# A change to a kernel

A Trainium2 kernel in Tile. Each change is traced through the code before it is run; then its result is given, and at the end why.

## The inputs

From the reference program:

~~~python
D_MODEL = 1024
BATCH = 1
SEQ = 256
DEPTH = 1
GRID_W = 64
CTX_LEN = 256
HEAD_DIM = 64
EPS = 1e-6
ATTN_HEADS = 8
ATTN_KV_HEADS = 2
ATTN_GROUP = ATTN_HEADS // ATTN_KV_HEADS
ATTN_WIDTH = ATTN_HEADS * HEAD_DIM
ATTN_KV_WIDTH = ATTN_KV_HEADS * HEAD_DIM
Q_BLOCK = 128
ROPE_THETA = 10000.0
HYENA_WIDTH = 256
HYENA_ORDER = 2
HYENA_SHORT = 3
HYENA_BANDS = 16
HYENA_POS_DIM = 1 + 2 * HYENA_BANDS
HYENA_FILTER_HIDDEN = 64
HYENA_DECAY_TARGET = 1e-2
HYENA_FAST_DECAY = 0.3
HYENA_SLOW_DECAY = 1.5
RWKV_HEADS = 4
RWKV_WIDTH = RWKV_HEADS * HEAD_DIM
RWKV_DECAY_RANK = 64
RWKV_ICLR_RANK = 64
RWKV_GATE_RANK = 128
RWKV_GN_EPS = 64e-5
RWKV_SPLITS = (RWKV_WIDTH, RWKV_WIDTH, RWKV_WIDTH, 2 * RWKV_DECAY_RANK, 2 * RWKV_ICLR_RANK, RWKV_GATE_RANK)
RWKV_PROJ = 3 * RWKV_WIDTH + 2 * RWKV_DECAY_RANK + 2 * RWKV_ICLR_RANK + RWKV_GATE_RANK
LRU_WIDTH = 256
LRU_BLOCKS = 4
LRU_BLOCK = LRU_WIDTH // LRU_BLOCKS
LRU_CONV = 4
LRU_C = 8.0
N_BRANCH = 4
N_GROUPS = 4
~~~

The reference program's inputs, by name, type and shape:

~~~text
x: float32 [1, 256, 1024]
c: float32 [1, 1024]
ctx: float32 [1, 256, 1024]
c_ctx: float32 [1024]
ada_w: float32 [1, 1024, 6144]
ada_b: float32 [1, 6144]
w_in: float32 [1, 1024, 7296]
q_norm: float32 [1, 64]
k_norm: float32 [1, 64]
hy_conv_w: float32 [1, 3, 768]
hy_conv_b: float32 [1, 768]
hy_f1: float32 [1, 33, 64]
hy_fb1: float32 [1, 64]
hy_f2: float32 [1, 64, 64]
hy_fb2: float32 [1, 64]
hy_f3: float32 [1, 64, 1024]
hy_skip: float32 [1, 2, 256]
rw_mu: float32 [1, 2, 1152]
rw_w0: float32 [1, 2, 256]
rw_w2: float32 [1, 2, 64, 256]
rw_a0: float32 [1, 2, 256]
rw_a2: float32 [1, 2, 64, 256]
rw_g2: float32 [1, 128, 256]
rw_k_k: float32 [1, 256]
rw_k_a: float32 [1, 256]
rw_r_k: float32 [1, 4, 64]
rw_ln_w: float32 [1, 256]
rw_ln_b: float32 [1, 256]
lru_conv_w: float32 [1, 4, 256]
lru_conv_b: float32 [1, 256]
lru_wa: float32 [1, 2, 4, 64, 64]
lru_ba: float32 [1, 2, 256]
lru_wx: float32 [1, 2, 4, 64, 64]
lru_bx: float32 [1, 2, 256]
lru_lambda: float32 [1, 2, 256]
w_br_attn: float32 [1, 512, 1024]
w_br_hyena: float32 [1, 256, 1024]
w_br_rwkv: float32 [1, 256, 1024]
w_br_lru: float32 [1, 256, 1024]
w_out: float32 [1, 1024, 1024]
moe_w_grp: float32 [1, 1024, 4]
moe_b_grp: float32 [1, 4]
moe_w_rt: float32 [1, 1024, 16]
moe_b_rt: float32 [1, 16]
moe_w1: float32 [1, 16, 1024, 512]
moe_w3: float32 [1, 16, 1024, 512]
moe_w2: float32 [1, 16, 512, 1024]
~~~

## The kernel

This version passes the check below. Parts that the changes do not touch are left out, as marked.

~~~python
import math
from contextlib import ExitStack
import numpy as np
import concourse.bass as bass
import concourse.tile as tile
from concourse import mybir
from concourse._compat import with_exitstack
F32 = mybir.dt.float32
F32R = mybir.dt.float32r
I32 = mybir.dt.int32
AF = mybir.ActivationFunctionType
ALU = mybir.AluOpType
AX = mybir.AxisListType
PSUM = bass.MemoryType.PSUM
D = 1024
S = 256
EPS = 1e-6
NE = 16
NSTAT = 2
RANK = [(1, 0, 128), (3, 0, 128), (5, 0, 96), (0, 0, 64), (0, 64, 64), (4, 0, 64), (4, 64, 64), (6, 0, 64),
        (6, 64, 64), (5, 96, 32), (2, 0, 32), (2, 32, 32), (2, 64, 32), (2, 96, 32)]
NGRP = NSTAT + 1 + max(g for g, _, _ in RANK)
assert len(RANK) == NE - NSTAT
NGRP += NGRP % 2
_PV = {}
def _pv_layout():
    off = 0
    for name, n in (
        ("c", 8), ("cc", 8), ("ada_b", 48), ("q_norm", 1), ("k_norm", 1),
        ("hcw", 18), ("hcb", 6), ("fb1", 1), ("fb2", 1), ("skip", 4),
        ("mu", 18), ("w0", 4), ("a0", 4), ("k_k", 2), ("k_a", 2), ("r_k", 2),
        ("ln_w", 2), ("ln_b", 2), ("lcw", 8), ("lcb", 2), ("lba", 4), ("lbx", 4), ("lam", 4),
    ):
        _PV[name] = (off, n)
        off += n
    return off
_NPV = _pv_layout()
def _cols(v):
    return np.ascontiguousarray(v.reshape(-1, 128).T)
def _pack_params(i):
    z = np.zeros(64, np.float32)
    parts = [
        _cols(i["c"]), _cols(i["c_ctx"]), _cols(i["ada_b"]),
        _cols(np.concatenate([i["q_norm"].ravel()] * 2)), _cols(np.concatenate([i["k_norm"].ravel()] * 2)),
        _cols(i["hy_conv_w"]), _cols(i["hy_conv_b"]),
        _cols(np.concatenate([z, i["hy_fb1"].ravel()])), _cols(np.concatenate([i["hy_fb2"].ravel(), z])),
        _cols(i["hy_skip"]), _cols(i["rw_mu"]), _cols(i["rw_w0"]), _cols(i["rw_a0"]),
        _cols(i["rw_k_k"]), _cols(i["rw_k_a"]), _cols(i["rw_r_k"]), _cols(i["rw_ln_w"]), _cols(i["rw_ln_b"]),
        _cols(i["lru_conv_w"]), _cols(i["lru_conv_b"]), _cols(i["lru_ba"]), _cols(i["lru_bx"]), _cols(i["lru_lambda"]),
    ]
    return np.ascontiguousarray(np.concatenate(parts, axis=1), dtype=np.float32)
_CN = {}
_CN_OFF = [0]
def _consts():
    outs = ([], [], [])
    def add(name, a, g=0):
        a = np.asarray(a, np.float32)
        if a.shape[0] < 128:
            a = np.concatenate([a, np.zeros((128 - a.shape[0],) + a.shape[1:], np.float32)])
        a = a.reshape(128, -1)
        _CN[name] = (sum(b.shape[1] for b in outs[g]), a.shape[1])
        outs[g].append(a)
    def add2(name, a):
        add(name, a, 1)
    def add3(name, a):
        add(name, a, 2)
# ... lines 67 to 75 left out
    _FEAT = np.ascontiguousarray(feat.T, dtype=np.float32)
# ... lines 77 to 110 left out
    tt = np.arange(64)
# ... lines 112 to 137 left out
_CONST, _CONSTH, _CONSTL = _consts()
T_Q, T_K, T_V, T_HY, T_R, T_RK, T_RV, T_W1, T_A1, T_G1, T_LG, T_LX, T_GT = (
    0, 4, 5, 6, 12, 14, 16, 18, 19, 20, 21, 23, 25)
def _tile_w_in(w):
    w = w.reshape(D, 7296)
    q = w[:, :512].reshape(D, 2, 4, 64).transpose(0, 2, 1, 3).reshape(D, 512)
    w = np.concatenate([q, w[:, 512:]], 1)
    return np.ascontiguousarray(w.reshape(8, 128, 57, 128).transpose(2, 1, 0, 3).reshape(57, 128, 1024))
def _tile_ada(w):
    return np.ascontiguousarray(w.reshape(8, 128, 12, 512).transpose(2, 1, 0, 3).reshape(12, 128, 4096))
def _blockdiag(i):
    out = np.zeros((128, 2, 2, 2, 128), np.float32)
    for a, name in enumerate(("lru_wa", "lru_wx")):
        w = i[name].reshape(2, 4, 64, 64)
        for d in range(2):
            for n in range(4):
                h = n % 2
                out[h * 64:h * 64 + 64, a, d, n // 2, h * 64:h * 64 + 64] = w[d, n]
    return out.reshape(128, 1024)
def _attn_rows(w):
    return np.ascontiguousarray(w.reshape(2, 4, 64, D).transpose(1, 0, 2, 3).reshape(512, D))
def _filter_pack(i):
    out = np.zeros((128, 1024), np.float32)
    out[:64] = i["hy_f3"].reshape(64, 1024)
    out[64:97, :256] = _FEAT
    out[64:97, 256:320] = i["hy_f1"].reshape(33, 64)
    out[64:128, 320:384] = i["hy_f2"].reshape(64, 64)
    return out
# ... lines 166 to 183 left out
class _Slots:
    def __init__(self, tc):
        self.tc = tc
        self.tag_of = {}
        self.last = {}
    def tile(self, pool, shape, dt, name, tag=None, bufs=1):
        tag = tag or name
        t = pool.tile(shape, dt, name=name, tag=tag, bufs=bufs)
        self.tag_of[t.tensor.name] = (pool.name, tag)
        return t
    def note(self, o, ins):
        n = getattr(getattr(o, "tensor", None), "name", None)
        key = self.tag_of.pop(n, None)
        if key is None:
            return
        if key in self.last:
            self.tc.add_manual_dep(ins.ins, self.last[key].ins.name, mybir.DependencyInfo(
                mybir.DependencyClass.NoSync, mybir.DependencyReason.SCHED_ONLY), reason="slots in order")
        self.last[key] = ins
class _Eng:
    def __init__(self, eng, slots):
        self._e, self._s = eng, slots
    def __getattr__(self, n):
        f = getattr(self._e, n)
        def g(*a, **k):
            r = f(*a, **k)
            self._s.note(k["out"] if "out" in k else a[0], r)
            if k.get("accum_out") is not None:
                self._s.note(k["accum_out"], r)
            return r
        return g
def body(ctx, tc, I, out, dbg=None, upto=None):
    nc = tc.nc
    P = 128
    dbg = dbg or {}
    slots = _Slots(tc)
    V, A, G, T, SP = (_Eng(e, slots) for e in (nc.vector, nc.scalar, nc.gpsimd, nc.tensor, nc.sync))
    mul, add, sub = ALU.mult, ALU.add, ALU.subtract
    def tap(name, ap):
        if name in dbg:
            nc.sync.dma_start(dbg[name], ap)
    def pool(name, stack, side="left", space=None):
        k = {"space": space} if space else {"side": side}
        return stack.enter_context(tc.tile_pool(name=name, bufs=1, **k))
    cp = pool("const", ctx)
    sy, sw, smix, sps = (ctx.enter_context(ExitStack()) for _ in range(4))
    keep = pool("keep", ctx)
    yp = pool("branches", sy)
    wp = pool("wstream", sw)
    mp = pool("mix", smix, side="right")
    ps = pool("psum", sps, space=PSUM)
    RAW, HI = 2, 3
    MA, MB = 7, 4
    B2, B4, O2, O4 = 13, 6, 6, 2
    def alloc(pool_, shape, tag, bufs, dt=F32):
        def f(name, dt=dt):
            return slots.tile(pool_, [P] + shape, dt, name, tag, bufs)
        return f
    b2, b4, b8 = alloc(mp, [512], "b2", B2), alloc(mp, [32, 32], "b4", B4), alloc(mp, [32, 64], "b8", 2)
    o2, o4 = alloc(mp, [512], "o2", O2), alloc(mp, [1024], "o4", O4)
    pj_, mm_, mo_ = alloc(ps, [512], "pj", 2), alloc(ps, [512], "mm", 4), alloc(ps, [512], "mo", 2)
    def pj():
        return pj_("pj")
    def mm():
        return mm_("mm")
    def mo():
        return mo_("mo")
    def act(o, i, f=AF.Copy, **k):
        A.activation(out=o, in_=i, func=f, **k)
    def stt(o, a, s, b, op0=mul, op1=add, eng=V):
        eng.scalar_tensor_tensor(out=o, in0=a, scalar=s, in1=b, op0=op0, op1=op1)
    def ts(o, a, s1, s2=None, op0=mul, op1=add, eng=V):
        if s2 is None:
            eng.tensor_scalar(out=o, in0=a, scalar1=s1, scalar2=None, op0=op0)
        else:
            eng.tensor_scalar(out=o, in0=a, scalar1=s1, scalar2=s2, op0=op0, op1=op1)
    def tt(o, a, b, op=mul, eng=V):
        eng.tensor_tensor(out=o, in0=a, in1=b, op=op)
    def cpy(o, i):
        V.tensor_copy(out=o, in_=i)
    def red(o, i, op=add):
        V.tensor_reduce(out=o, in_=i, axis=AX.X, op=op)
    def mmul(o, l, r, start=True, stop=True, shared=False):
        T.matmul(out=o, lhsT=l, rhs=r, start=start, stop=stop, skip_group_check=shared)
    def small(name, shape, bufs=1, p_=cp, dt=F32):
        return slots.tile(p_, [P] + shape, dt, name, name, bufs)
    NCA = 258
# ... lines 271 to 274 left out
    xin = slots.tile(mp, [P, 4, D], F32, "xin", "b16", 1)
    A.dma_start(xin[:, 0:2], I["ctx"].rearrange("(a p) d -> p a d", p=P))
    A.dma_start(xin[:, 2:4], I["x"].rearrange("(a p) d -> p a d", p=P))
    A.dma_start(cst[:, NCA:], I["cst"][:, NCA:])
    def pc(name):
        o, n = _PV[name]
        return pv[:, o:o + n]
    def cn(name):
        o, n = _CN[name]
        return cst[:, o:o + n]
    ident = cn("ident")
    def tr(o, i):
        T.transpose(out=o, in_=i, identity=ident[:i.shape[0], :i.shape[0]])
    def rsqrt(y, x, tag=""):
        t = small("rsq" + tag, [16], 1)[:, :x.free_size()]
        V.tensor_scalar(out=t.bitcast(I32), in0=x.bitcast(I32), scalar1=1, scalar2=None, op0=ALU.arith_shift_right)
        ts(y.bitcast(I32), t.bitcast(I32), -1.0, float(0x5f3759df))
        for _ in range(3):
            stt(t, y, -0.5, y, mul, mul)
            tt(t, t, x)
            stt(y, t, 1.5, y, add, mul)
    def head_rsqrt(sqs, scale, eps, n, psa, big, tag):
        na = n // 128
        nt = len(sqs)
        pn = psa()
        for i, sq in enumerate(sqs):
# ... lines 301 to 329 left out
    def rawt(more=False):
        if more and extra:
            return extra[0]("raw2")
        return slots.tile(wp, [P, 1024], F32, "raw", "raw", RAW)
# ... lines 334 to 350 left out
    def row(v):
        return rowB[v // 2][:, v % 2]
    def ada_rows():
        for q in range(2):
            rowB[q] = slots.tile(keep, [P, 2, D], F32, f"rowB{q}", f"h0{q}", 1)
# ... lines 356 to 371 left out
    def ada_step(n=1):
        for _ in range(n):
            next(rows_left, None)
# ... lines 375 to 386 left out
    hcx = [[slots.tile(wp if s_ else keep, [P, 8, 256], F32R, f"h{s_}{q}", f"h{s_}{q}", 1) for q in range(2)] for s_ in range(2)]
# ... lines 388 to 398 left out
    def split(w, hf):
        hi = slots.tile(wp, [P, 512], F32R, "whi", "whi", HI)
        lo = slots.tile(wp, [P, 512], F32R, "wlo", "wlo", HI)
        w = w[:, hf * 512:hf * 512 + 512]
        act(hi, w)
        cnt[0] += 1
        tt(lo, w, hi.bitcast(F32), sub, eng=G if cnt[0] % 3 else V)
        return hi, lo
    def proj(tile_i, both):
        w = rawt(True)
        SP.dma_start(w, I["w_in"][tile_i])
        p = pj()
        for hf in range(2):
            hi, lo = split(w, hf)
            for s_ in ((0, 1) if both else (1,)):
                o = p[:, s_ * 256:(s_ + 1) * 256] if both else p[:, 0:256]
                for jj in range(4):
                    j = 4 * hf + jj
                    ws = slice(jj * 128, (jj + 1) * 128)
                    mmul(o, hi[:, ws], hcx[s_][0][:, j], j == 0 and s_ == (0 if both else 1), False, both)
                    mmul(o, hi[:, ws], hcx[s_][1][:, j], False, False, both)
                    mmul(o, lo[:, ws], hcx[s_][0][:, j], False, j == 7, both)
        return p if both else p[:, 0:256]
# ... lines 422 to 425 left out
    def shift_mix(o, p, m, n):
        o3 = o.rearrange("p (n t) -> p n t", n=n)
        p3 = p.rearrange("p (n t) -> p n t", n=n)
        act(o, p, AF.Copy, scale=muc[:, m:m + 1])
        stt(o3[:, :, 1:], p3[:, :, :-1], mu[:, m:m + 1], o3[:, :, 1:])
        stt(o3[:, :, :-1], p3[:, :, 1:], mu[:, 9 + m:10 + m], o3[:, :, :-1])
    rwa = b2("rwa")
    rw2, ra2 = rwa[:, :256], rwa[:, 256:]
    rg2 = slots.tile(mp, [P, 256], F32, "rg2", "rg2", 1)
# ... lines 435 to 448 left out
    vT = [b2(f"vT{i}") for i in range(2)]
# ... lines 450 to 455 left out
    for i in range(2):
        act(kk[i], kT[i], AF.Copy, scale=pc("k_k")[:, i:i + 1])
        sq = b2("sq")
        act(sq, kk[i], AF.Square)
        sqs.append(sq)
    for i, pb in enumerate(head_rsqrt(sqs, 1.0, 1e-12, 512, mm, b8, "r")):
        tt(kk[i], pb, kk[i])
    rT = [slots.tile(mp, [P, 256], F32, f"rT{i}", f"rT{i}", 1) for i in range(2)]
    for i in range(2):
        shift_mix(rT[i], proj(T_R + i, False), i, 1)
    gs = slots.tile(mp, [P, 256], F32, "gs", "gs", 1)
    shift_mix(gs, proj(T_G1, False), 8, 1)
    act(gs, gs, AF.Tanh, scale=0.5)
    ts(gs, gs, 0.5, 0.5)
    fch = [slots.tile(mp, [P, 2, 8], F32, f"f{d}", f"f{d}", 1) for d in range(2)]
    kds = [slots.tile(mp, [P, 256], F32, f"kds{i}", f"kds{i}", 1) for i in range(2)]
    Xs = slots.tile(mp, [P, 32, 2, 64], F32, "Xs", "b16", 1)
    QX = b8("QX").rearrange("p (d h i c) s -> p d h i c s", d=2, i=2, h=2)
    AT1 = slots.tile(mp, [P, 16, 32], F32, "AT1", "at1", 1)
    KR = [[slots.tile(mp, [P, 768], F32, f"kr{d}{i}", "kr", 4) for i in range(2)] for d in range(2)]
    DN = [[None] * 2 for d in range(2)]
    def Kt(d, i, c8):
        o = c8 * 64 if c8 < 4 else 256 + (c8 - 4) * 128
        return KR[d][i][:, o:o + 64]
    def Rt(d, i, c8):
        o = 320 + (c8 - 4) * 128
        return KR[d][i][:, o:o + 64]
    def natural(src, name, big, psa, n=4):
        o = big(name).rearrange("p (a c) -> p a c", a=4)
        pb = psa()
        for a in range(n):
            tr(pb[:, a * 128:(a + 1) * 128], src[:, a * 128:(a + 1) * 128])
        act(o.rearrange("p a c -> p (a c)"), pb)
        return o
    Vn = [natural(vT[i], f"Vn{i}", b2, mm) for i in range(2)]
    vX = [slots.tile(mp, [P, 256], F32, f"vX{i}", f"vX{i}", 1) for i in range(2)]
    for i in range(2):
        cpy(vX[i], vT[i][:, 256:])
    ne = -math.exp(-0.5)
    def unit_keys(i, d):
        c = 2 * d + i
        pz = mm()
        mmul(pz, rw2[64 * d:64 * d + 64, i * 128:(i + 1) * 128], tw[64 * d:64 * d + 64, :])
        lw = b2(f"kt{d}{i}")
        act(lw, pz, AF.Tanh, scale=0.5, bias=hw0[:, c:c + 1])
        ts(lw, lw, 0.5 * ne, 0.5 * ne)
        L = b2("L")
        r_ = slice(None, None, -1) if d else slice(None)
        V.tensor_tensor_scan(out=L[:, r_], data0=cn("rm"), data1=lw[:, r_], initial=0.0, op0=mul, op1=add)
        e_ = 0 if d else 63
        Lc = L.rearrange("p (c t) -> p c t", t=64)
        f = fch[d][:, i]
        if d == 0:
            tt(f[:, 0:7], Lc[:, 0:7, e_], Lc[:, 1:8, e_], add)
            act(f[:, 0:7], f[:, 0:7], AF.Exp, scale=0.5)
        else:
            tt(f[:, 1:4], Lc[:, 1:4, e_], Lc[:, 0:3, e_], add)
            tt(f[:, 5:8], Lc[:, 5:8, e_], Lc[:, 4:7, e_], add)
            tt(f[:, 0:1], Lc[:, 0:1, e_], Lc[:, 7:8, e_], add)
            act(f[:, 0:4], f[:, 0:4], AF.Exp, scale=0.5)
            act(f[:, 5:8], f[:, 5:8], AF.Exp, scale=0.5)
        le = small("le", [8, 1], 2)
        ts(le, Lc[:, :, e_:e_ + 1], -0.5)
        tt(Lc, Lc, le.to_broadcast([P, 8, 64]), add)
        Lm = L
        E3 = b2("E3")
        act(E3, Lm, AF.Exp, scale=-1.0)
        KRx = KR[d][i][:, 256:].rearrange("p (c q t) -> p c q t", c=4, q=2)
        er = b2("er")[:, :256]
# ... lines 525 to 527 left out
        tt(lw, Lm, lw, sub, eng=G)
# ... lines 529 to 534 left out
        act(ta, pa, AF.Tanh, scale=0.5, bias=ha0[:, c:c + 1])
# ... lines 536 to 542 left out
        KN = b4("KN").rearrange("p a b -> p (a b)")
        KN4 = KN.rearrange("p (t q s) -> p t q s", t=4, q=4)
        four = lambda x: x.rearrange("p (t c s) -> p t c s", t=4, c=2)
        tt(KN4[:, :, 0::3], four(kd), four(E3))
        stt(ta, ta, 1.0, kk[i], add, mul)
        stt(KN4[:, :, 1:3], four(ta), -0.5, four(E3), mul, mul)
        return KN
    def unit_products(i, d, KN):
        for h in range(2):
            hs = slice(64 * h, 64 * h + 64)
            m = 16 * d + 8 * i + 4 * h
            pc_, px_, pt_ = mm(), mm(), mm() if d else None
            for c8 in range(8):
                c = c8 % 2
                vs, us = slice(64 * c, 64 * c + 64), slice(64 - 64 * c, 128 - 64 * c)
                kd_, nb_ = (KN[hs, (2 * c8 + q) * 64:(2 * c8 + q) * 64 + 64] for q in (c, 1 - c))
                Kc = Kt(d, i, c8)[hs]
                if c8 < 4:
                    o = slice(c8 * 64, c8 * 64 + 64)
                    mmul(pc_[vs, o], kd_, Kc)
                    mmul(pc_[us, o], *((Kc, nb_) if d else (nb_, Kc)))
                else:
                    k0 = 256 + (c8 - 4) * 128
                    o = slice((c8 - 4) * 128, (c8 - 4) * 128 + 128)
                    KRc = KR[d][i][hs, k0:k0 + 128]
                    mmul(px_[vs, o], kd_, KRc)
                    if d:
                        mmul(px_[us, o.start:o.start + 64], Kc, nb_)
                        mmul(px_[us, o.start + 64:o.stop], nb_, KRc[:, 64:])
                    else:
                        mmul(px_[us, o], nb_, KRc)
                if d:
                    mmul(pt_[us, (c8 // 2) * 32:(c8 // 2) * 32 + 32], nb_, Kc[:, :32])
            mk = cn(f"mask{d}").rearrange("p (c t) -> p c t", c=2).unsqueeze(1).to_broadcast([P, 2, 2, 64])
            p4 = px_.rearrange("p (t c q s) -> p t c q s", t=2, c=2, q=2)
            tt(Xs[:, m:m + 2], pc_[:, :256].rearrange("p (t c s) -> p t c s", t=2, c=2), mk)
            tt(Xs[:, m + 2:m + 4], p4[:, :, :, 0], mk)
            if d:
                tt(AT1[:, m - 16:m - 12], pt_[:, :128].rearrange("p (t s) -> p t s", t=4),
                   cn("late1").unsqueeze(1).to_broadcast([P, 4, 32]))
            tt(QX[:, d, h, i], px_.rearrange("p (c q s) -> p c q s", c=4, q=2)[:, :, 1],
               cn(f"inc{d}").unsqueeze(1).to_broadcast([P, 4, 64]))
        dn = DN[d][i] = b4("dn").rearrange("p a b -> p (a b)").rearrange("p (c k) -> p c k", c=8)
        for c2 in range(2):
            pb = mm()
            for c4 in range(4):
                o = (4 * c2 + c4) * 128
# ... lines 590 to 598 left out
    TT = b8("TT")
# ... lines 600 to 603 left out
        rows = slice(32 * q, 32 * q + 32)
# ... lines 605 to 612 left out
    VA, VB = b4("VA"), b4("VB")
# ... lines 614 to 639 left out
    for c in range(2):
        a0, b0 = 64 * c, 64 * c + 32
        act(TT[a0:a0 + 32, 0:16, 32:64], pO[a0:a0 + 32].rearrange("p (m t) -> p m t", m=16))
        cpy(TT[b0:b0 + 32, 16:32, 0:32], pO[b0:b0 + 32].rearrange("p (m t) -> p m t", m=16))
    order = [[0, 1, 2, 3, 4, 5, 6, 7], [3, 2, 1, 0, 7, 6, 5, 4]]
    Sts = [[slots.tile(mp, [P, 2, 128], F32, f"St{d}{k}", f"St{d}{k}", 1) for k in range(2)] for d in range(2)]
    for d in range(2):
        for k in range(2):
            G.memset(Sts[d][k], 0.0)
    py = mm().rearrange("p (i c s) -> p i c s", i=2, c=4)
    first = True
    for step in range(8):
        st = []
        for d in range(2):
            c8 = order[d][step]
            t_, c = c8 // 2, c8 % 2
            vs, us = slice(64 * c, 64 * c + 64), slice(64 - 64 * c, 128 - 64 * c)
            m0 = 16 * d + t_
            So = Sts[d][step % 2]
            VU = slots.tile(mp, [P, 2, 128], F32, f"VU{d}", f"VU{d}", 2)
            for i in range(2):
                G.tensor_copy(out=VU[vs, i], in_=Vn[i][vs, t_])
            pz = mm()
            for i in range(2):
                for h in range(2):
                    hs = slice(64 * h, 64 * h + 64)
                    mmul(pz[us, i * 128 + 64 * h:i * 128 + 64 * h + 64], Xs[vs, m0 + 8 * i + 4 * h, c, :],
                         Vn[i][vs, t_, hs], i + h == 0, not step, True)
            if step:
                for i in range(2):
                    mmul(pz[us, i * 128:i * 128 + 128], Kt(d, i, c8), So[:, i], False, True, True)
            zs = slots.tile(mp, [P, 2, 128], F32, f"zs{d}", f"zs{d}", 1)
            (act if d else cpy)(zs[us].rearrange("p i v -> p (i v)"), pz[us, :256])
            st.append((c8, c, vs, us, m0, So, VU, zs))
        for d, (c8, c, vs, us, m0, So, VU, zs) in enumerate(st):
            pu = mm()
            for i in range(2):
                for h in range(2):
                    hs = slice(64 * h, 64 * h + 64)
                    mmul(pu[us, i * 128 + 64 * h:i * 128 + 64 * h + 64], TT[us, m0 + 8 * i + 4 * h, :], zs[us, i, hs])
            (act if d else cpy)(VU[us].rearrange("p i v -> p (i v)"), pu[us, :256])
        for d, (c8, c, vs, us, m0, So, VU, zs) in enumerate(st):
            if step < 7:
                pS = mm()
                for i in range(2):
                    for h in range(2):
                        hs = slice(64 * h, 64 * h + 64)
                        mmul(pS[hs, i * 128 + 64 * h:i * 128 + 64 * h + 64], DN[d][i][:, c8, hs], VU[:, i, hs],
                             True, True, True)
                s1 = Sts[d][(step + 1) % 2]
                pS3 = pS[:, :256].rearrange("p (i v) -> p i v", i=2)
                for h in range(2):
                    hs = slice(64 * h, 64 * h + 64)
                    f_ = fch[d][hs, :, c8:c8 + 1].to_broadcast([64, 2, 64])
                    if step:
                        tt(s1[hs, :, hs], pS3[hs, :, hs], So[hs, :, hs], add)
                        tt(s1[hs, :, hs], s1[hs, :, hs], f_)
                    else:
                        tt(s1[hs, :, hs], pS3[hs, :, hs], f_)
            if c8 >= 4:
                for i in range(2):
                    o = py[:, i, c8 - 4, :]
                    mmul(o, So[:, i], Rt(d, i, c8), first, False, True)
                    first = False
                    for h in range(2):
                        hs = slice(64 * h, 64 * h + 64)
                        mmul(o[hs], VU[:, i, hs], QX[:, d, h, i, c8 - 4, :], False, True, True)
    ys = b2("ys")
    act(ys, py.rearrange("p i c s -> p (i c s)"))
    pm = mm()
    mmul(pm, cn("blk"), ys)
    stt(ys, pm, -1.0 / 64, ys)
    sq = b2("sq")
    act(sq, ys, AF.Square)
    rsb = head_rsqrt([sq], 1.0 / 64, 64e-5, 512, mm, b2, "r")[0]
    tt(ys, rsb, ys)
    rk = b2("rk")
# ... lines 717 to 721 left out
    yrw = slots.tile(yp, [P, 2, 256], F32, "yrw", "yrw", 1)
# ... lines 723 to 730 left out
    MAGIC = 12582912.0
# ... lines 732 to 737 left out
    dft3 = dft.rearrange("p (a f) -> p a f", a=2)
    def sine(o, p, b, rows):
        a_ = b2("sin")[rows]
        a, k = a_[:, :256], a_[:, 256:]
        ts(a, p, b, None, add)
        ts(k, a, 1.0 / (2 * math.pi), MAGIC)
        ts(k, k, MAGIC, None, sub)
        stt(a, k, -6.28125, a)
        stt(a, k, -(2 * math.pi - 6.28125), a)
        ts(a, a, 3.1415925, -3.1415925, ALU.min, ALU.max)
        act(o, a, AF.Sin)
# ... lines 749 to 797 left out
    act(l1, l1, AF.Exp, scale=-1.0)
# ... lines 799 to 814 left out
    ylr = slots.tile(yp, [P, 2, 256], F32, "ylr", "ylr", 1)
# ... lines 816 to 819 left out
        act(xc, p, AF.Identity, scale=lcw[:, 2 + i:3 + i], bias=pc("lcb")[:, i:i + 1])
# ... lines 821 to 861 left out
        act(g0, g0, AF.Tanh, scale=math.sqrt(2 / math.pi))
# ... lines 863 to 867 left out
    sq = o2("ksq")
    act(sq, kp, AF.Square)
    kf = o2("kf")
    act(kf, kp, AF.Copy, scale=pc("k_norm"))
    tt(kf, head_rsqrt([sq], 1.0 / 64, EPS, 512, mo, o4, "o")[0], kf)
    rot, rpc, rps = cn("rot"), cn("ropec"), cn("ropes")
    def rope(x):
        pr = mo()[:, :256]
        mmul(pr, rot, x)
        t = o2("rop")[:, :256]
        tt(t, pr, rps)
        tt(x, x, rpc, eng=G)
        tt(x, x, t, add, eng=G)
    rope(kf[:, 256:])
    vs = o2("vs")
    act(vs, proj(T_V, True))
    vn = natural(vs, "vn", o2, mo)
    idf = b4("idft").rearrange("p a b -> p (a b)")
    A.dma_start(idf, I["csth"][:, 1536:2560])
    idf = idf.rearrange("p (f t) -> p f t", f=4)
    z6 = [b2(f"z{q}").rearrange("p (i t) -> p i t", i=2) for q in range(3)]
    hcw = pc("hcw")
    for c in range(6):
        p = proj(T_HY + c, False)
        ada_step()
        z = z6[c // 2][:, c % 2]
        act(z, p, AF.Identity, scale=hcw[:, 6 + c:7 + c], bias=pc("hcb")[:, c:c + 1])
        stt(z[:, 1:], p[:, :-1], hcw[:, c:c + 1], z[:, 1:])
        stt(z[:, :-1], p[:, 1:], hcw[:, 12 + c:13 + c], z[:, :-1])
    yhy = slots.tile(yp, [P, 2, 256], F32, "yhy", "yhy", 1)
    y = z6[0]
    for o in range(2):
# ... lines 900 to 910 left out
        R_, I_ = (q.rearrange("p (f c) -> p f c", f=2) for q in (pR, pI))
# ... lines 912 to 915 left out
        s1, t1 = b2("s1").rearrange("p (f c) -> p f c", f=2), b2("t1").rearrange("p (f c) -> p f c", f=2)
# ... lines 917 to 921 left out
        tt(s0, s0, t0, sub, eng=G)
        tt(s1, s1, t1, add, eng=G)
# ... lines 924 to 929 left out
        for i in range(2):
            stt(yo[:, i], y[:, i], pc("skip")[:, 2 * o + i:2 * o + i + 1], pO[:, i * 256:i * 256 + 256])
        tt(yo, yo, z6[1 + o], eng=G)
        y = yo
    tap("hy", yhy)
    yat = slots.tile(yp, [P, 4, 256], F32, "yat", "yat", 1)
    for i in range(4):
        p = proj(T_Q + i, False)
        ada_step()
        qs = o2("qf")
        q_, sq = qs[:, :256], qs[:, 256:]
        act(sq, p, AF.Square)
        act(q_, p, AF.Copy, scale=pc("q_norm"))
        pq = mo()
        for a in range(2):
            mmul(pq[:, a * 2:a * 2 + 2], sq[:, a * 128:a * 128 + 128], cn("blk2"))
        rqx, rq = small("rqx", [4], 2), small("rq", [4], 2)
        ts(rqx, pq[:, :4], 1.0 / 64, EPS)
        rsqrt(rq, rqx, "o")
        ts(rq, rq, 0.125)
        rope(q_)
        pTs = []
        for h in range(2):
            hs = slice(64 * h, 64 * h + 64)
            pr_ = [o2("prob") for a in range(2)]
            st = small("sst", [2, 4], 3)
            for a in range(2):
                pz = mo()
                mmul(pz, q_[hs, a * 128:a * 128 + 128], kf[hs, :])
                red(st[:, a, 0:1], pz, ALU.max)
                r1 = rq[:, 2 * a + h:2 * a + h + 1]
                stt(st[:, a, 1:2], st[:, a, 0:1], -1.0, r1, mul, mul)
                act(pr_[a], pz, AF.Exp, scale=r1, bias=st[:, a, 1:2], accum_out=st[:, a, 2:3])
                V.reciprocal(out=st[:, a, 3:4], in_=st[:, a, 2:3])
                ts(pr_[a], pr_[a], st[:, a, 3:4], eng=G)
            pT = o4("pT").rearrange("p (k q) -> p k q", k=4)
            for k2 in range(2):
                pt = mo()
                for k_ in range(2):
                    for a in range(2):
# ... lines 970 to 987 left out
    x2 = slots.tile(post, [P, 2, D], F32, "x2", "x2", 1)
    A.dma_start(x2, I["x"].rearrange("(a p) d -> p a d", p=P))
    late = slots.tile(post, [P, _CONSTL.shape[1]], F32, "cstl", "cstl", 1)
    A.dma_start(late, I["cstl"])
    def cl(name):
        o, n = _CN[name]
        return late[:, o:o + n]
    mT = slots.tile(mg, [P, 8, 256], F32, "mT", "mT", 1)
    mh = ml = pw = None
    def w_out_part(j):
        cpy(mh[:, j], mT[:, j])
        tt(ml[:, j], mT[:, j], mh[:, j].bitcast(F32), sub)
        w = rawt()
        SP.dma_start(w, I["w_out"][j * 128:(j + 1) * 128, :])
        for hf in range(2):
            hi, lo = split(w, hf)
            for a in range(2):
                as_ = slice(a * 128, a * 128 + 128)
                o = pw[2 * a + hf]
                mmul(o, mh[:, j, as_], hi, j == 0, False)
                mmul(o, ml[:, j, as_], hi, False, False)
                mmul(o, mh[:, j, as_], lo, False, j == 7)
    k0 = {0: 0, 1: 4, 2: 6, 3: 8}
    for n_, (br, yb, nk) in enumerate(((3, ylr, 2), (2, yrw, 2), (0, yat, 4), (1, yhy, 2))):
        yh, yl, wh, wl = [], [], [], []
        for k2 in range(nk // 2):
            a = slots.tile(mg, [P, 512], F32R, "yh", "yh", 2)
            b = slots.tile(mg, [P, 512], F32R, "yl", "yl", 2)
# ... lines 1016 to 1029 left out
        for m in range(8):
            pg = proj(T_GT + 8 * br + m, False)
            ada_step()
            tg = slots.tile(mg, [P, 256], F32, "tg", "tg", 2)
# ... lines 1034 to 1040 left out
            if n_ == 0:
                stt(mT[:, m], tg, 1.0, pb, add, mul)
            else:
                stt(tg, tg, 1.0, pb, add, mul)
                tt(mT[:, m], mT[:, m], tg, add, eng=V if n_ == 3 else G)
            if n_ == 3:
                if m == 0:
                    mh, ml = (m8(n).rearrange("p (k c) -> p k c", k=8) for n in ("mh", "ml"))
                    pw = [mm() for _ in range(4)]
                w_out_part(m)
    ada_step(32)
    tap("mT", mT)
    for a in range(2):
        for hf in range(2):
            hs = slice(hf * 512, hf * 512 + 512)
            t = slots.tile(mg, [P, 512], F32, "xo", "xo", 2)
            stt(t, pw[2 * a + hf], 0.5, row(0)[:, hs], mul, mul)
            tt(x2[:, a, hs], x2[:, a, hs], t, add)
    tap("x2", x2)
# ... lines 1060 to 1063 left out
    p2 = pool("post2", ctx)
    ps2 = pool("psum2", ctx, space=PSUM)
    hb_, mb_ = alloc(ps2, [512], "hb", 4), alloc(ps2, [512], "mb", 4)
    def hb():
        return hb_("hb")
    def mb():
        return mb_("mb")
# ... lines 1071 to 1073 left out
    h2h, h2l = (slots.tile(p2, [P, 2, 8, 128], F32R, n, n, 1) for n in ("h2h", "h2l"))
# ... lines 1075 to 1079 left out
        for hf in range(2):
# ... lines 1081 to 1091 left out
        hv = h2[:, a].rearrange("p (c j) -> p j c", j=8)
# ... lines 1093 to 1108 left out
    def first_max(x, name):
        mx, e, oh = small(name + "m", [2, 1], 1, p2), small(name + "e", [2, 4], 1, p2), small(name + "o", [2, 4], 1, p2)
        red(mx, x, ALU.max)
        tt(e, x, mx.to_broadcast([P, 2, 4]), ALU.is_equal)
        stt(e, e, -16.0, io4, mul, add)
        ix = small(name + "i", [2, 1], 1, p2)
        red(ix, e, ALU.min)
        tt(oh, e, ix.to_broadcast([P, 2, 4]), ALU.is_equal)
        return mx, oh
# ... lines 1118 to 1176 left out
    lt_, slot = small("late", [2, 16], 1, p2), small("slot", [2, 16], 1, p2)
# ... lines 1178 to 1184 left out
    NP = NGRP // 2
# ... lines 1186 to 1197 left out
    def wtile():
        wn[0] += 1
        if wn[0] <= NSTAT * 6 and wn[0] > MA or (wn[0] > NSTAT * 6 and wn[0] % (MA + MB) >= MA):
            return slots.tile(moeB, [P, 2048], F32, "wB", "wB", MB)
        return slots.tile(moeA, [P, 2048], F32, "wA", "wA", MA)
    def wload(name, e, half):
        w = wtile()
        src = I[name]
        src = src[e] if isinstance(e, int) else src[bass.ds(e, 1)].rearrange("a d n -> (a d) n")
        j = src.shape[0] // 128
        src = src.rearrange("(p j) n -> p j n", j=j)
        jj = j // 2
        SP.dma_start(w.rearrange("p (j n) -> p j n", j=jj), src[:, half * jj:(half + 1) * jj])
        return w
# ... lines 1212 to 1216 left out
    def eid(e):
        if isinstance(e, int):
            return e
        if e not in regs:
            r = e[1]
            regs[e] = nc.values_load(eidi[0:1, r:r + 1], engines=[mybir.EngineType.SP], min_val=0, max_val=NE - 1,
                                     skip_runtime_bounds_check_because="sum over a one-hot of 16 experts")
        return regs[e]
    def subs(o, n):
        if n == 96:
            return [(o, 64), (o + 64, 32)]
        return [(o, n)]
    def gather(gp):
        Dh = slots.tile(p2, [P, 2, 256], F32R, "Dh", "Dh", 2)
        Dw = slots.tile(p2, [P, 2, 256], F32, "Dw", "Dw", 2)
        t = slots.tile(p2, [P, 2, 256], F32, "Dt", "Dt", 1)
# ... lines 1233 to 1250 left out
    def expert_group(g, gT, Dw):
# ... lines 1252 to 1265 left out
        rows = slice(0, used)
        a_ = slots.tile(p2, [P, 512], F32, "act", "act", 2)
# ... lines 1268 to 1272 left out
        aT = slots.tile(p2, [P, 4, 128], F32, "aT", "aT", 2)
# ... lines 1274 to 1277 left out
        cw = small("cw", [1], 2, p2)
        red(cw, pd[:, :256])
        DT = slots.tile(p2, [P, 256], F32R, "DT", "DT", 2)
        ts(DT, pd[:, :256], 0.0, None, ALU.is_gt)
        py_ = [mb() for _ in range(2)]
        ws = [[wload("w2", eid(e), half) for e, _, _ in groups[g]] for half in range(2)]
        for half in range(2):
            for jj in range(2):
                j = 2 * half + jj
                for hf in range(2):
                    for w, (e, o, n) in zip(ws[half], groups[g]):
                        for o_, n_ in subs(o, n):
                            mmul(py_[hf][o_:o_ + n_], aT[:, j, o_:o_ + n_],
                                 w[:, jj * 1024 + hf * 512:jj * 1024 + hf * 512 + 512], j == 0, j == 3)
        yh, yl = (slots.tile(p2, [P, 1024], F32R, n, n, 2) for n in ("yeh", "yel"))
        for hf in range(2):
            hs = slice(hf * 512, hf * 512 + 512)
            yw = slots.tile(p2, [P, 512], F32, "yw", "yw", 2)
            act(yw[rows], py_[hf][rows], AF.Copy, scale=cw[rows])
            cpy(yh[rows, hs], yw[rows])
            tt(yl[rows, hs], yw[rows], yh[rows, hs].bitcast(F32), sub, eng=G)
        return yh, yl, DT, rows
    def scatter(ys_):
        for a in range(2):
            as_ = slice(a * 128, a * 128 + 128)
            for hf in range(2):
                hs = slice(hf * 512, hf * 512 + 512)
                po = mb()
                n = len(ys_)
                for q, (yh, yl, DT, rows) in enumerate(ys_):
                    mmul(po, DT[rows, as_], yh[rows, hs], q == 0, False)
                    mmul(po, DT[rows, as_], yl[rows, hs], False, q == n - 1)
                t = slots.tile(p2, [P, 512], F32, "sct", "sct", 2)
                tt(t, po, row(3)[:, hs])
                tt(x2[:, a, hs], x2[:, a, hs], t, add, eng=G)
# ... lines 1313 to 1321 left out
    with tc.If(over > 0):
# ... lines 1323 to 1329 left out
        for a in range(2):
            hs_ = slots.tile(p2, [P, 8, 128], F32, "yeh", "yeh", 2)
# ... lines 1332 to 1337 left out
        for e in range(NE):
            w13 = [[wload(name, e, half) for half in range(2)] for name in ("w1", "w3")]
            w2_ = [wload("w2", e, half) for half in range(2)]
            for a in range(2):
# ... lines 1342 to 1348 left out
                a_ = slots.tile(p2, [P, 512], F32, "act", "act", 2)
# ... lines 1350 to 1354 left out
                aT = slots.tile(p2, [P, 4, 128], F32, "aT", "aT", 2)
                act(aT.rearrange("p j s -> p (j s)"), pt)
                for hf in range(2):
# ... lines 1358 to 1362 left out
                    t = slots.tile(p2, [P, 512], F32, "sct", "sct", 2)
# ... lines 1364 to 1368 left out
def tile_hybrid_mixers_moe(ctx: ExitStack, tc: tile.TileContext, inputs, out):
    body(ctx, tc, inputs, out)
def kernel(**inputs):
# ... lines 1372 to 1376 left out
    for name, a in prepare(inputs).items():
        a = np.ascontiguousarray(a)
        arrays[f"in_{name}_dram"] = a
        aps[name] = nc.dram_tensor(f"in_{name}_dram", a.shape, mybir.dt.from_np(a.dtype), kind="ExternalInput").ap()
    out = nc.dram_tensor("out_0_dram", (S, D), F32, kind="ExternalOutput").ap()
# ... lines 1382 to 1386 left out
~~~

## The check

Each version is built for the chip and then run in the instruction-level simulator with its race detector on. The run must end, and the outputs must be finite and agree with the reference within bounds. A version can fail by a data race, a semaphore race, a deadlock, NaN or inf, wrong values, a read of memory that it has not written, or a refusal by the build. The simulator fills memory that was never written with NaN and refuses most reads of bytes that still belong to an earlier tile. Tile gives a tile its slot at its first write; tiles of one tag take their slots in the order in which the code first writes them, while other ready work may be reordered; a deadlock over slots is found when the kernel is built. The race detector takes semaphore waits and drains, with what follows from them, as order. Queue order serves between TensorE's matmuls and transposes, except in the row-tile case below; on another engine it does not order a compute instruction's write after an earlier compute instruction's read, whatever the distance. It also counts as data races, when nothing orders them, two engines on one PSUM bank and 32-partition quadrant, reads included; two matmuls from different row tiles of one tiling mode into one bank and quadrant; and two Pool instructions in which different Q7 cores both read or both write the same 16 partitions, the cores being counted from each operand's start partition. A wait on an engine's compute instruction covers its earlier compute instructions. Most reads of SBUF or PSUM bytes last written under another tensor's name are refused, padding included.

## Change 1, to the kernel above

~~~diff
--- before.py
+++ after.py
@@ -234,14 +234,14 @@
     ps = pool("psum", sps, space=PSUM)
     RAW, HI = 2, 3
     MA, MB = 7, 4
-    B2, B4, O2, O4 = 13, 6, 6, 2
+    B2, B4, O2, O4 = 11, 7, 6, 2
     def alloc(pool_, shape, tag, bufs, dt=F32):
         def f(name, dt=dt):
             return slots.tile(pool_, [P] + shape, dt, name, tag, bufs)
         return f
     b2, b4, b8 = alloc(mp, [512], "b2", B2), alloc(mp, [32, 32], "b4", B4), alloc(mp, [32, 64], "b8", 2)
     o2, o4 = alloc(mp, [512], "o2", O2), alloc(mp, [1024], "o4", O4)
-    pj_, mm_, mo_ = alloc(ps, [512], "pj", 2), alloc(ps, [512], "mm", 4), alloc(ps, [512], "mo", 2)
+    pj_, mm_, mo_ = alloc(ps, [512], "pj", 2), alloc(ps, [512], "mm", 3), alloc(ps, [512], "mo", 3)
     def pj():
         return pj_("pj")
     def mm():
@@ -467,7 +467,7 @@
     shift_mix(gs, proj(T_G1, False), 8, 1)
     act(gs, gs, AF.Tanh, scale=0.5)
     ts(gs, gs, 0.5, 0.5)
-    fch = [slots.tile(mp, [P, 2, 8], F32, f"f{d}", f"f{d}", 1) for d in range(2)]
+    fch = small("fch", [2, 2, 8])
     kds = [slots.tile(mp, [P, 256], F32, f"kds{i}", f"kds{i}", 1) for i in range(2)]
     Xs = slots.tile(mp, [P, 32, 2, 64], F32, "Xs", "b16", 1)
     QX = b8("QX").rearrange("p (d h i c) s -> p d h i c s", d=2, i=2, h=2)
@@ -487,7 +487,12 @@
             tr(pb[:, a * 128:(a + 1) * 128], src[:, a * 128:(a + 1) * 128])
         act(o.rearrange("p a c -> p (a c)"), pb)
         return o
-    Vn = [natural(vT[i], f"Vn{i}", b2, mm) for i in range(2)]
+    Vn = b4("Vn").rearrange("p a b -> p (a b)").rearrange("p (t i c) -> p t i c", t=4, i=2)
+    for i in range(2):
+        pb = mm()
+        for a in range(4):
+            tr(pb[:, a * 128:(a + 1) * 128], vT[i][:, a * 128:(a + 1) * 128])
+        act(Vn[:, :, i], pb.rearrange("p (a c) -> p a c", a=4))
     vX = [slots.tile(mp, [P, 256], F32, f"vX{i}", f"vX{i}", 1) for i in range(2)]
     for i in range(2):
         cpy(vX[i], vT[i][:, 256:])
@@ -504,16 +509,14 @@
         V.tensor_tensor_scan(out=L[:, r_], data0=cn("rm"), data1=lw[:, r_], initial=0.0, op0=mul, op1=add)
         e_ = 0 if d else 63
         Lc = L.rearrange("p (c t) -> p c t", t=64)
-        f = fch[d][:, i]
+        f = fch[:, d, i]
         if d == 0:
             tt(f[:, 0:7], Lc[:, 0:7, e_], Lc[:, 1:8, e_], add)
-            act(f[:, 0:7], f[:, 0:7], AF.Exp, scale=0.5)
         else:
-            tt(f[:, 1:4], Lc[:, 1:4, e_], Lc[:, 0:3, e_], add)
-            tt(f[:, 5:8], Lc[:, 5:8, e_], Lc[:, 4:7, e_], add)
-            tt(f[:, 0:1], Lc[:, 0:1, e_], Lc[:, 7:8, e_], add)
-            act(f[:, 0:4], f[:, 0:4], AF.Exp, scale=0.5)
-            act(f[:, 5:8], f[:, 5:8], AF.Exp, scale=0.5)
+            tt(f[:, 0:3], Lc[:, 3:0:-1, e_], Lc[:, 2::-1, e_], add)
+            tt(f[:, 3:4], Lc[:, 0:1, e_], Lc[:, 7:8, e_], add)
+            tt(f[:, 4:7], Lc[:, 7:4:-1, e_], Lc[:, 6:3:-1, e_], add)
+        act(f[:, 0:7], f[:, 0:7], AF.Exp, scale=0.5)
         le = small("le", [8, 1], 2)
         ts(le, Lc[:, :, e_:e_ + 1], -0.5)
         tt(Lc, Lc, le.to_broadcast([P, 8, 64]), add)
@@ -551,7 +554,7 @@
         for h in range(2):
             hs = slice(64 * h, 64 * h + 64)
             m = 16 * d + 8 * i + 4 * h
-            pc_, px_, pt_ = mm(), mm(), mm() if d else None
+            pc_, px_ = mm(), mm()
             for c8 in range(8):
                 c = c8 % 2
                 vs, us = slice(64 * c, 64 * c + 64), slice(64 - 64 * c, 128 - 64 * c)
@@ -572,13 +575,13 @@
                     else:
                         mmul(px_[us, o], nb_, KRc)
                 if d:
-                    mmul(pt_[us, (c8 // 2) * 32:(c8 // 2) * 32 + 32], nb_, Kc[:, :32])
+                    mmul(pc_[us, 256 + (c8 // 2) * 32:288 + (c8 // 2) * 32], nb_, Kc[:, :32])
             mk = cn(f"mask{d}").rearrange("p (c t) -> p c t", c=2).unsqueeze(1).to_broadcast([P, 2, 2, 64])
             p4 = px_.rearrange("p (t c q s) -> p t c q s", t=2, c=2, q=2)
             tt(Xs[:, m:m + 2], pc_[:, :256].rearrange("p (t c s) -> p t c s", t=2, c=2), mk)
             tt(Xs[:, m + 2:m + 4], p4[:, :, :, 0], mk)
             if d:
-                tt(AT1[:, m - 16:m - 12], pt_[:, :128].rearrange("p (t s) -> p t s", t=4),
+                tt(AT1[:, m - 16:m - 12], pc_[:, 256:384].rearrange("p (t s) -> p t s", t=4),
                    cn("late1").unsqueeze(1).to_broadcast([P, 4, 32]))
             tt(QX[:, d, h, i], px_.rearrange("p (c q s) -> p c q s", c=4, q=2)[:, :, 1],
                cn(f"inc{d}").unsqueeze(1).to_broadcast([P, 4, 64]))
@@ -642,68 +645,62 @@
         act(TT[a0:a0 + 32, 0:16, 32:64], pO[a0:a0 + 32].rearrange("p (m t) -> p m t", m=16))
         cpy(TT[b0:b0 + 32, 16:32, 0:32], pO[b0:b0 + 32].rearrange("p (m t) -> p m t", m=16))
     order = [[0, 1, 2, 3, 4, 5, 6, 7], [3, 2, 1, 0, 7, 6, 5, 4]]
-    Sts = [[slots.tile(mp, [P, 2, 128], F32, f"St{d}{k}", f"St{d}{k}", 1) for k in range(2)] for d in range(2)]
-    for d in range(2):
-        for k in range(2):
-            G.memset(Sts[d][k], 0.0)
+    Sts = [slots.tile(mp, [P, 2, 2, 128], F32, f"St{k}", f"St{k}", 1) for k in range(2)]
+    for k in range(2):
+        G.memset(Sts[k], 0.0)
     py = mm().rearrange("p (i c s) -> p i c s", i=2, c=4)
     first = True
+    hv = [slice(0, 64), slice(64, 128)]
     for step in range(8):
+        So, Sn = Sts[step % 2], Sts[(step + 1) % 2]
         st = []
         for d in range(2):
             c8 = order[d][step]
-            t_, c = c8 // 2, c8 % 2
-            vs, us = slice(64 * c, 64 * c + 64), slice(64 - 64 * c, 128 - 64 * c)
-            m0 = 16 * d + t_
-            So = Sts[d][step % 2]
+            c = c8 % 2
             VU = slots.tile(mp, [P, 2, 128], F32, f"VU{d}", f"VU{d}", 2)
-            for i in range(2):
-                G.tensor_copy(out=VU[vs, i], in_=Vn[i][vs, t_])
-            pz = mm()
+            G.tensor_copy(out=VU[hv[c]], in_=Vn[hv[c], c8 // 2])
+            st.append((c8, c8 // 2, hv[c], hv[1 - c], 16 * d + c8 // 2, VU))
+        pz = mm()
+        for d, (c8, t_, vs, us, m0, VU) in enumerate(st):
             for i in range(2):
                 for h in range(2):
-                    hs = slice(64 * h, 64 * h + 64)
-                    mmul(pz[us, i * 128 + 64 * h:i * 128 + 64 * h + 64], Xs[vs, m0 + 8 * i + 4 * h, c, :],
-                         Vn[i][vs, t_, hs], i + h == 0, not step, True)
-            if step:
+                    mmul(pz[us, i * 128 + 64 * h:i * 128 + 64 * h + 64], Xs[vs, m0 + 8 * i + 4 * h, c8 % 2, :],
+                         Vn[vs, t_, i, hv[h]], i + h == 0, not step, True)
+        if step:
+            for d, (c8, t_, vs, us, m0, VU) in enumerate(st):
                 for i in range(2):
-                    mmul(pz[us, i * 128:i * 128 + 128], Kt(d, i, c8), So[:, i], False, True, True)
-            zs = slots.tile(mp, [P, 2, 128], F32, f"zs{d}", f"zs{d}", 1)
-            (act if d else cpy)(zs[us].rearrange("p i v -> p (i v)"), pz[us, :256])
-            st.append((c8, c, vs, us, m0, So, VU, zs))
-        for d, (c8, c, vs, us, m0, So, VU, zs) in enumerate(st):
-            pu = mm()
+                    mmul(pz[us, i * 128:i * 128 + 128], Kt(d, i, c8), So[:, d, i], False, True, True)
+        zs = slots.tile(mp, [P, 2, 128], F32, "zs", "zs", 2)
+        cpy(zs.rearrange("p i v -> p (i v)"), pz[:, :256])
+        pu = mm()
+        for d, (c8, t_, vs, us, m0, VU) in enumerate(st):
             for i in range(2):
                 for h in range(2):
-                    hs = slice(64 * h, 64 * h + 64)
-                    mmul(pu[us, i * 128 + 64 * h:i * 128 + 64 * h + 64], TT[us, m0 + 8 * i + 4 * h, :], zs[us, i, hs])
+                    mmul(pu[us, i * 128 + 64 * h:i * 128 + 64 * h + 64], TT[us, m0 + 8 * i + 4 * h, :], zs[us, i, hv[h]])
+        for d, (c8, t_, vs, us, m0, VU) in enumerate(st):
             (act if d else cpy)(VU[us].rearrange("p i v -> p (i v)"), pu[us, :256])
-        for d, (c8, c, vs, us, m0, So, VU, zs) in enumerate(st):
-            if step < 7:
-                pS = mm()
+        if step < 7:
+            pS = mm().rearrange("p (d i v) -> p d i v", d=2, i=2)
+            for d, (c8, t_, vs, us, m0, VU) in enumerate(st):
                 for i in range(2):
                     for h in range(2):
-                        hs = slice(64 * h, 64 * h + 64)
-                        mmul(pS[hs, i * 128 + 64 * h:i * 128 + 64 * h + 64], DN[d][i][:, c8, hs], VU[:, i, hs],
-                             True, True, True)
-                s1 = Sts[d][(step + 1) % 2]
-                pS3 = pS[:, :256].rearrange("p (i v) -> p i v", i=2)
-                for h in range(2):
-                    hs = slice(64 * h, 64 * h + 64)
-                    f_ = fch[d][hs, :, c8:c8 + 1].to_broadcast([64, 2, 64])
-                    if step:
-                        tt(s1[hs, :, hs], pS3[hs, :, hs], So[hs, :, hs], add)
-                        tt(s1[hs, :, hs], s1[hs, :, hs], f_)
-                    else:
-                        tt(s1[hs, :, hs], pS3[hs, :, hs], f_)
-            if c8 >= 4:
+                        mmul(pS[hv[h], d, i, hv[h]], DN[d][i][:, c8, hv[h]], VU[:, i, hv[h]], True, True, True)
+            for h in range(2):
+                f_ = fch[hv[h], :, :, step:step + 1].to_broadcast([64, 2, 2, 64])
+                o = Sn[hv[h], :, :, hv[h]]
+                if step:
+                    tt(o, pS[hv[h], :, :, hv[h]], So[hv[h], :, :, hv[h]], add)
+                    tt(o, o, f_)
+                else:
+                    tt(o, pS[hv[h], :, :, hv[h]], f_)
+        if step >= 4:
+            for d, (c8, t_, vs, us, m0, VU) in enumerate(st):
                 for i in range(2):
                     o = py[:, i, c8 - 4, :]
-                    mmul(o, So[:, i], Rt(d, i, c8), first, False, True)
+                    mmul(o, So[:, d, i], Rt(d, i, c8), first, False, True)
                     first = False
                     for h in range(2):
-                        hs = slice(64 * h, 64 * h + 64)
-                        mmul(o[hs], VU[:, i, hs], QX[:, d, h, i, c8 - 4, :], False, True, True)
+                        mmul(o[hv[h]], VU[:, i, hv[h]], QX[:, d, h, i, c8 - 4, :], False, True, True)
     ys = b2("ys")
     act(ys, py.rearrange("p i c s -> p (i c s)"))
     pm = mm()
@@ -882,6 +879,20 @@
     vs = o2("vs")
     act(vs, proj(T_V, True))
     vn = natural(vs, "vn", o2, mo)
+    yat = slots.tile(yp, [P, 4, 256], F32, "yat", "yat", 1)
+    rqx, rq = small("rqx", [4, 4]), small("rq", [4, 4])
+    for i in range(4):
+        p = proj(T_Q + i, False)
+        sq, q_ = o2("qsq")[:, :256], yat[:, i]
+        act(sq, p, AF.Square)
+        act(q_, p, AF.Copy, scale=pc("q_norm"))
+        pq = mo()
+        for a in range(2):
+            mmul(pq[:, a * 2:a * 2 + 2], sq[:, a * 128:a * 128 + 128], cn("blk2"))
+        ts(rqx[:, i], pq[:, :4], 1.0 / 64, EPS)
+        rope(q_)
+    rsqrt(rq.rearrange("p i k -> p (i k)"), rqx.rearrange("p i k -> p (i k)"), "o")
+    ts(rq, rq, 0.125)
     idf = b4("idft").rearrange("p a b -> p (a b)")
     A.dma_start(idf, I["csth"][:, 1536:2560])
     idf = idf.rearrange("p (f t) -> p f t", f=4)
@@ -932,22 +943,9 @@
         tt(yo, yo, z6[1 + o], eng=G)
         y = yo
     tap("hy", yhy)
-    yat = slots.tile(yp, [P, 4, 256], F32, "yat", "yat", 1)
     for i in range(4):
-        p = proj(T_Q + i, False)
         ada_step()
-        qs = o2("qf")
-        q_, sq = qs[:, :256], qs[:, 256:]
-        act(sq, p, AF.Square)
-        act(q_, p, AF.Copy, scale=pc("q_norm"))
-        pq = mo()
-        for a in range(2):
-            mmul(pq[:, a * 2:a * 2 + 2], sq[:, a * 128:a * 128 + 128], cn("blk2"))
-        rqx, rq = small("rqx", [4], 2), small("rq", [4], 2)
-        ts(rqx, pq[:, :4], 1.0 / 64, EPS)
-        rsqrt(rq, rqx, "o")
-        ts(rq, rq, 0.125)
-        rope(q_)
+        q_ = yat[:, i]
         pTs = []
         for h in range(2):
             hs = slice(64 * h, 64 * h + 64)
@@ -957,7 +955,7 @@
                 pz = mo()
                 mmul(pz, q_[hs, a * 128:a * 128 + 128], kf[hs, :])
                 red(st[:, a, 0:1], pz, ALU.max)
-                r1 = rq[:, 2 * a + h:2 * a + h + 1]
+                r1 = rq[:, i, 2 * a + h:2 * a + h + 1]
                 stt(st[:, a, 1:2], st[:, a, 0:1], -1.0, r1, mul, mul)
                 act(pr_[a], pz, AF.Exp, scale=r1, bias=st[:, a, 1:2], accum_out=st[:, a, 2:3])
                 V.reciprocal(out=st[:, a, 3:4], in_=st[:, a, 2:3])
@@ -1292,10 +1290,8 @@
         yh, yl = (slots.tile(p2, [P, 1024], F32R, n, n, 2) for n in ("yeh", "yel"))
         for hf in range(2):
             hs = slice(hf * 512, hf * 512 + 512)
-            yw = slots.tile(p2, [P, 512], F32, "yw", "yw", 2)
-            act(yw[rows], py_[hf][rows], AF.Copy, scale=cw[rows])
-            cpy(yh[rows, hs], yw[rows])
-            tt(yl[rows, hs], yw[rows], yh[rows, hs].bitcast(F32), sub, eng=G)
+            act(yh[rows, hs], py_[hf][rows], AF.Copy, scale=cw[rows])
+            stt(yl[rows, hs], py_[hf][rows], cw[rows], yh[rows, hs].bitcast(F32), mul, sub)
         return yh, yl, DT, rows
     def scatter(ys_):
         for a in range(2):
~~~

### Trace

1. The diff, hunk by hunk.
- Constants: `B2` 13 to 11, `B4` 6 to 7. PSUM tag `mm` goes from 4 banks to 3, `mo` from 2 to 3.
- `fch`: two `mp` tiles become one `[2, 2, 8]` tile in `cp`.
- `Vn`: two `b2` tiles become one `b4` tile laid out (t i c).
- `unit_keys`: `f` for d = 1 is stored in step order, with one Exp over 0:7.
- `unit_products`: `pt_` goes, and its matmuls move to `pc_` columns 256 to 383.
- Recurrence: both directions share `pz`, `zs`, `pu`, `pS` and the two `Sts` tiles.
- Attention: the q projection, rope and `rsqrt` move ahead of `idft`, and q is kept in `yat[:, i]`.
- `expert_group`: `yw` is removed; `yh` and `yl` are taken straight from `py_`.

2. PSUM total. Each tile of `[512]` fp32 is 2 KiB, one bank. Before: 2 + 4 + 2 = 8 banks. After: 2 + 3 + 3 = 8. The pool still fits exactly. What remains is whether every user of `mm` manages with 3.

3. `mm` in `unit_products`. `pc_, px_ = mm(), mm()` holds two, where three were held before. The following `pb = mm()` needs one, and the earlier pair is released after the V operations. Three are enough.

4. `mm` in the recurrence. `py = mm()` is requested before the loop, but its first write is `mmul(o, So[:, d, i], Rt(d, i, c8), first, ...)` at step 4. From there it holds one bank until `act(ys, ...)`. Two banks remain for `pz`, `pu`, `pS`. At step 5, `pz` is freed by the `zs` copy, `pu` by the two `VU` copies, and `pS` by the `tt` reads. No instruction needs three of these at once. After the loop, `pm` and the `head_rsqrt` banks come when `py` has been read. No cycle is visible here.

5. `mm` further down. At branch `n_ == 3`, m = 0, the code runs `pw = [mm() for _ in range(4)]`, which the diff leaves alone. `w_out_part(0)` then writes `o = pw[2 * a + hf]`. With hf = 0 it writes `pw[0]` (a = 0) and `pw[2]` (a = 1); with hf = 1, `pw[1]` and `pw[3]`. So four first writes of tag `mm` occur at j = 0.

6. When could any of these four be released? The group is `j == 0` for start and `j == 7` for the last matmul, so `pw[0]` is written again at j = 1 through 7. Its final accessor is `stt(t, pw[2 * a + hf], 0.5, row(0)[:, hs], mul, mul)`, after the m loop. At j = 0 the tag's three slots go to `pw[0]`, `pw[2]`, `pw[1]`; `pw[3]` needs a fourth. Each holder is released only after its j = 7 matmul, and that needs `whi` and `wlo` tiles (`HI` = 3 of each), while the hf = 1 tiles of every j stay held for the matmuls into `pw[3]`. `pw[0]` also cannot be read before j = 7. This is a cycle over slots.

7. Does the tag have another source by then? `mm()` returns `mm_("mm")`, and `mm_` is `alloc(ps, [512], "mm", 3)`. The same loop still calls `proj`, whose `pj()` draws on the same `ps`, and `ps2` with its own `hb`, `mb` is opened only after the `pw` reads. Lines 970 to 987 are left out and could in principle rebind `mm_`; no printed line does so. Nothing printed gives a fourth bank, and `mo` is a different tag whose extra bank does not serve `mm`.

8. Recurrence partitions. At step 0, c8 = 0 and 3, so c = 0 and 1. At step 3, c8 = 3 and 0. At step 7, 7 and 4. Parities are always opposite, so `us` is one half for d = 0 and the other for d = 1. `cpy(zs..., pz[:, :256])` therefore reads 128 written partitions. The `i + h == 0` start clears only the bank's quadrants that it writes, as the Trainium skill's PSUM page states for the zero region; each direction owns two quadrants, so neither clears the other's. Row tiles 0 to 63 and 64 to 127 write different quadrants as well.

9. `pu` is read by ScalarE for d = 1 and VectorE for d = 0. These are different quadrants, which do not collide.

10. `pS` uses columns (d, i, v) of 512. `pS[hv[h], d, i, hv[h]]` writes exactly the diagonal blocks that `tt` reads. Start flags clear bits, but each product is a single matmul, so no sum is lost. Off-diagonal blocks of `Sts` remain at the memset's 0.

11. Decay indices for d = 1. Index 0 = `Lc` 3 + 2, formerly f[3], used at step 0 with c8 = 3. Index 3 = 0 + 7, formerly f[0], c8 = 0. Index 4 = 7 + 6, formerly f[7], c8 = 7. Index 6 = 5 + 4, c8 = 5. Step 7 does not read f. For d = 0, the step equals c8. Values agree.

12. `pc_` columns 256 to 383 for d = 1. Per (c8 // 2), both parities write both halves, so `AT1` reads written data; the row tile is `hs` throughout one h.

13. `Vn` first write: `act(Vn[:, :, i], ...)` covers all t for each i. The Pool copy reads and writes the same start partition with shape [64, 2, 128]. `b4` demand: four `dn`, `VA`, `VB` and `Vn` make 7, matching `B4`. The `b2` demand in unseen lines cannot be counted.

14. Attention. `yat[:, i]` holds q until head work for i has read it; the lines that then write the result are left out. `rq[:, i, 2a + h]` is written by the batched `rsqrt` over 16 columns, the width of `rsq`. During the q projection `o2` holds `kf`, `vs`, `vn`, `qsq` and `rop`, within 6.

15. `expert_group`: `stt` takes one PSUM tensor, a `[P, 1]` scalar, and SBUF `yh`; that is a single PSUM input, which VectorE allows.

16. Weighing. The shared recurrence, the decays and the expert tail close on the code. The four `pw` accumulators against three `mm` slots do not close: the cycle is independent of timing and arises in allocation, before any simulated access could race. The reservation is the omitted block that could rebind `mm_`. Forecast: the build finds a deadlock over slots at the first write of `pw[3]`.

Verdict before the run: it deadlocks (chance of passing: 4 in 100).

### Result

The version deadlocked.

~~~text
DeadlockException: Deadlock detected!
Tile mm_4907 (needed by I-4929, InstMatmult from kernel.py::209) is waiting for a slot of tag 'mm' (without tag= or offset=, a tile's tag is its name) of pool 'psum' (bufs=3); all of that tag's slots are held by mm_4904, mm_4905, mm_4906.
Tile raw2_5282 (needed by I-5283, InstDMACopy from kernel.py::209) is waiting for a slot of tag 'raw2' (without tag= or offset=, a tile's tag is its name) of pool 'merge' (bufs=3); all of that tag's slots are held by raw2_5072, raw2_5142, raw2_5212.
Tile mo_5319 (needed by I-5320, InstMatmult from kernel.py::209) is waiting for a slot of tag 'mo' (without tag= or offset=, a tile's tag is its name) of pool 'psum' (bufs=3); all of that tag's slots are held by mo_5109, mo_5179, mo_5249.
Tile whi_5075 (needed by I-5077, InstActivation from kernel.py::209) is waiting for a slot of tag 'whi' (without tag= or offset=, a tile's tag is its name) of pool 'wstream' (bufs=3); all of that tag's slots are held by whi_4922, whi_4992, whi_5062.
Tile raw_5260 (needed by I-5261, InstDMACopy from kernel.py::209) is waiting for a slot of tag 'raw' (without tag= or offset=, a tile's tag is its name) of pool 'wstream' (bufs=2); all of that tag's slots are held by raw_5120, raw_5190.
If the tiles on a line above must be live at the same time, raise bufs= for their tag or give some of them another tag.
  line 1378, in kernel: with _tile.TileContext(nc) as tc:
~~~

## Trying a fix

Steps 5 and 6 found it: mm_4907 is `pw[3]`, wanted by I-4929, while mm_4904 to mm_4906 fill `bufs=3`; the raw, whi and mo lines follow. With all four accumulators open at once, a repair must supply a fourth bank; the one moved to `mo` keeps the new split.

~~~diff
--- before.py
+++ after.py
@@ -1045,5 +1045,5 @@
                 if m == 0:
                     mh, ml = (m8(n).rearrange("p (k c) -> p k c", k=8) for n in ("mh", "ml"))
-                    pw = [mm() for _ in range(4)]
+                    pw = [mm(), mm(), mm(), mo()]
                 w_out_part(m)
     ada_step(32)
~~~

Three accumulators fill `mm` and the fourth takes one `mo` bank, leaving two for the passing tiles, as many as the passing kernel had; the total stays 8. The m = 0 branch product likely takes its `mo` bank before `pw[3]` and frees it, so no cycle should form. The risk is a fault that the deadlock hid: a race or wrong values in the shared recurrence, or q overwritten in `yat` by the omitted lines. Chance of passing: 82 in 100.

The patched version passed the check.

The run confirms that the new split of the banks holds once `mo` supplies the fourth accumulator; it was not run on a chip. The patch cures the fault and keeps every other part of the change. It gives up one `mo` slot while the accumulators are open, which leaves two, the count before the change. Giving `mm` its fourth bank back would undo the split, and it was not run. That the m = 0 branch product takes a bank of `mo` rested on left-out lines; that it is read in the code before `w_out_part(m)` is printed.

## Why change 1 failed

The message gives the rule: tiles that must be live at the same time need as many slots in their tag, or another tag. Before the change `mm` had 4 slots, exactly enough for the four accumulators, whose reader `stt(t, pw[2 * a + hf], 0.5, ...)` stands after the m loop. The change left the tag 3.

On a chip. The build stops while the instructions are being ordered, so no program exists and nothing reaches a chip.

The trace in hindsight. The forecast was right, and steps 5 and 6 decided it. A false statement, without effect: step 3 says of `pc_, px_ = mm(), mm()` that it "holds two, where three were held before". The old line had `mm() if d else None`, so three were held for d = 1 only, and two for d = 0.

Step 7 left open whether omitted lines rebind `mm_`; the message shows `bufs=3` for `mm` in pool `psum`, so the waiting tile does draw on the reduced tag. The patched version passes with 3 `mm` slots in the recurrence, which settles step 4. It also settles that the `b2` demand, which step 13 could not count, fits. Step 14 rested partly on left-out lines; the patched version passes with the same code there.

To carry over. When a change lowers a tag's `bufs`, check every user of that tag, including code outside the diff, for the largest set of tiles live together; here accumulators open across a whole loop needed the removed slot.
